# A change to a kernel

A Trainium2 kernel in raw Bass for eight cores. Each change is traced through the code before it is run; then its result is given, and at the end why.

## The inputs

From the reference program:

~~~python
D_MODEL = 1024
BATCH = 8
SEQ = 4096
DEPTH = 2
N_MIXERS = 2
D_FF = 2816
NORM_EPS = 1e-6
GLA_HEADS = 4
GLA_DK = D_MODEL // 2
GLA_DV = D_MODEL
GLA_HEAD_K = GLA_DK // GLA_HEADS
GLA_HEAD_V = GLA_DV // GLA_HEADS
GLA_GATE_RANK = 16
GLA_TAU = 16.0
GLA_CHUNK = 64
GLA_IN = 2 * GLA_DK + 2 * GLA_DV + GLA_GATE_RANK
DIFF_HEADS = 8
DIFF_HEAD_DIM = D_MODEL // (2 * DIFF_HEADS)
DIFF_V_DIM = 2 * DIFF_HEAD_DIM
DIFF_IN = 3 * D_MODEL
Q_BLOCK = 128
kernel_name = "hybrid_gla_diffattn_macaron"
def setup_inputs(seed: int = 0) -> dict:
    key = jax.random.key(seed)
    ks = iter(jax.random.split(key, 64))
    def w(shape, fan_in):
        return jax.random.normal(next(ks), shape, jnp.float32) * (fan_in ** -0.5)
    def gain(n):
        return 1.0 + 0.02 * jax.random.normal(next(ks), (n,), jnp.float32)
    def small(shape, s):
        return s * jax.random.normal(next(ks), shape, jnp.float32)
    inp = {"x": jax.random.normal(next(ks), (BATCH, SEQ, D_MODEL), jnp.float32)}
    inp["l0_norm_ffn1"] = gain(D_MODEL)
    inp["l0_ffn1_w_in"] = w((D_MODEL, 2 * D_FF), D_MODEL)
    inp["l0_ffn1_w_down"] = w((D_FF, D_MODEL), D_FF)
    inp["l0_norm_mix"] = gain(D_MODEL)
    inp["l0_gla_w_in"] = w((D_MODEL, GLA_IN), D_MODEL)
    inp["l0_gla_w_gate2"] = w((GLA_GATE_RANK, GLA_DK), GLA_GATE_RANK)
    inp["l0_gla_b_gate2"] = small((GLA_DK,), 0.1)
    inp["l0_gla_norm_out"] = gain(GLA_HEAD_V)
    inp["l0_gla_w_out"] = w((GLA_DV, D_MODEL), GLA_DV)
    inp["l0_norm_ffn2"] = gain(D_MODEL)
    inp["l0_ffn2_w_in"] = w((D_MODEL, 2 * D_FF), D_MODEL)
    inp["l0_ffn2_w_down"] = w((D_FF, D_MODEL), D_FF)
    inp["l1_norm_ffn1"] = gain(D_MODEL)
    inp["l1_ffn1_w_in"] = w((D_MODEL, 2 * D_FF), D_MODEL)
    inp["l1_ffn1_w_down"] = w((D_FF, D_MODEL), D_FF)
    inp["l1_norm_mix"] = gain(D_MODEL)
    inp["l1_diff_w_in"] = w((D_MODEL, DIFF_IN), D_MODEL)
    inp["l1_diff_lambda_q1"] = small((DIFF_HEAD_DIM,), 0.1)
    inp["l1_diff_lambda_k1"] = small((DIFF_HEAD_DIM,), 0.1)
    inp["l1_diff_lambda_q2"] = small((DIFF_HEAD_DIM,), 0.1)
    inp["l1_diff_lambda_k2"] = small((DIFF_HEAD_DIM,), 0.1)
    inp["l1_diff_norm_out"] = gain(DIFF_V_DIM)
    inp["l1_diff_w_out"] = w((D_MODEL, D_MODEL), D_MODEL)
    inp["l1_norm_ffn2"] = gain(D_MODEL)
    inp["l1_ffn2_w_in"] = w((D_MODEL, 2 * D_FF), D_MODEL)
    inp["l1_ffn2_w_down"] = w((D_FF, D_MODEL), D_FF)
    inp["final_norm"] = gain(D_MODEL)
    return inp
~~~

## The kernel

This version passes the check below. Parts that the changes do not touch are left out, as marked.

~~~python
import numpy as np
import ml_dtypes
from collections import Counter
from contextlib import ExitStack
import concourse.bass as bass
import concourse.mybir as mybir
from concourse.bass_utils import run_bass_kernel_spmd
F32 = mybir.dt.float32
BF16 = mybir.dt.bfloat16
ALU = mybir.AluOpType
AF = mybir.ActivationFunctionType
D = 1024
SEQ = 4096
DFF = 2816
NHC = DFF // 128
KC = D // 128
TT = 512
NS = TT // 128
NT = SEQ // TT
# ... lines 20 to 25 left out
DMA_LAT = 2.0
CAST_LAT = 4.5
# ... lines 28 to 44 left out
        self.key = (self.name, self.epoch)
# ... lines 46 to 48 left out
class Tl:
    def __init__(self, name, dsem=None):
        self.name = name
        self.w = None
        self.r = []
        self.dsem = dsem
        self.dead = False
        self.wt = 0.0
        self.rt = 0.0
        self.weng = None
        self.qr = []
        self.qw = []
        self.open = False
    def idle(self):
        return not (self.qr or self.qw or self.open)
class K:
    def __init__(self, nc, stack, dry):
# ... lines 66 to 73 left out
        self.sp = Eng(self, "sp", h[4])
        self.engs = {"pe": self.pe, "act": self.act, "dve": self.dve, "pool": self.pool, "sp": self.sp}
# ... lines 76 to 78 left out
        self.live = []
        self.dfree = 0.0
        self.rows = False
        self.train = []
    def new_sem(self, name):
# ... lines 84 to 86 left out
        return self.stack.enter_context(self.nc.semaphore(f"s_{name}_{self.nsem}"))
    def dsem(self, name):
        key = ("dma", name, self.nsem)
        self.semof[key] = self.new_sem("d" + name)
        self.dcnt[key] = 0
        return key
    def tile(self, name, dma=False):
        t = Tl(name)
        if dma:
            t.dsem = self.dsem(name)
        return t
    def view(self, name, lo, hi, dsem=None):
        t = Tl(name, dsem)
        t.lo, t.hi = lo, hi
        pend = {}
        for o in list(self.live):
            if o.lo < hi and lo < o.hi:
                if not o.idle():
                    raise RuntimeError(f"view {name} over {o.name} in use")
                for d in ([o.w] if o.w else []) + o.r:
                    if pend.get(d[0], 0) < d[1]:
                        pend[d[0]] = d[1]
                t.rt = max(t.rt, o.wt, o.rt)
                self.live.remove(o)
                o.dead = True
        t.r = list(pend.items())
        self.live.append(t)
        return t
    def area_idle(self, lo, hi):
        return all(o.idle() for o in self.live if o.lo < hi and lo < o.hi)
    def _deps(self, eng, reads, writes):
        deps = {}
        for t in list(reads) + list(writes):
            if t.dead:
                raise RuntimeError(f"use of retired view {t.name}")
# ... lines 122 to 134 left out
    def _wait(self, eng, deps):
        for key, c in deps.items():
            if eng.ordered and key[0] == eng.name:
                continue
            if eng.known.get(key, 0) >= c:
                continue
            if key[0] != "dma":
                src = self.engs[key[0]]
                if key == src.key and c > src.count:
                    raise RuntimeError(f"wait on unissued inc: {eng.name} waits {key} {c} > {src.count}")
            if not self.dry:
                eng.h.wait_ge(self.semof[key], c)
            self.nwaits += 1
            eng.known[key] = c
            if key[0] != "dma":
                hk = self.engs[key[0]].hist.get((key, c))
                if hk:
                    for k2, c2 in hk.items():
                        if eng.known.get(k2, 0) < c2:
                            eng.known[k2] = c2
    def op(self, eng, fn, reads=(), writes=(), inc=True, us=0.2, rows=False):
        if eng.ordered and rows != self.rows:
            self.rows = rows
            us += MM_TURN
        st = eng.t
        for t in reads:
            if t.wt > st:
                st = t.wt
        for t in writes:
            if t.rt > st:
                st = t.rt
            if t.wt > st and not (eng.ordered and t.weng is eng):
                st = t.wt
        eng.t = st + us
        eng.busy += us
        vis = eng.t + eng.lat
        for t in reads:
            if vis > t.rt:
                t.rt = vis
        for t in writes:
            t.wt = vis
            t.weng = eng
        self.ninst += 1
        if not self.dry:
            self._wait(eng, self._deps(eng, reads, writes))
            ins = fn()
        if inc:
            if eng.count >= SEM_EPOCH and not eng.pending:
                eng.new_epoch()
            eng.count += 1
            if not self.dry:
                ins.then_inc(eng.sem, 1)
            my = (eng.key, eng.count)
            if not self.dry:
                eng.hist[my] = dict(eng.known)
            eng.pending = False
        else:
            my = (eng.key, eng.count + 1)
            eng.pending = True
        if not self.dry:
            for t in reads:
                t.r.append(my)
# ... lines 197 to 199 left out
    def dma(self, q, dst, src, pairs, us, train=False):
        assert dst.dsem is not None
        srcs = [] if src is None else (list(src) if isinstance(src, (list, tuple)) else [src])
        st = max([q.t] + [s.wt for s in srcs] + [dst.wt, dst.rt])
        ahead = self.train[-IN_FLIGHT] if train and len(self.train) >= IN_FLIGHT else None
        if ahead is not None:
            st = max(st, ahead[0])
        q.t = st + (0.6 if q is self.pool else 0.35 if q is self.act else 0.1)
        self.dfree = max(self.dfree, q.t) + us
        land = self.dfree + (CAST_LAT if q is self.pool else DMA_LAT)
        for s in srcs:
            s.rt = max(s.rt, land)
# ... lines 212 to 218 stand in the diff
        if ahead is not None and deps.get(ahead[1][0], 0) < ahead[1][1]:
            deps[ahead[1][0]] = ahead[1][1]
        self._wait(q, deps)
        sem = self.semof[dst.dsem]
        for o, i in pairs():
            q.h.dma_start(out=o, in_=i).then_inc(sem, 16)
            self.dcnt[dst.dsem] += 16
        my = (dst.dsem, self.dcnt[dst.dsem])
        for t in srcs:
            t.r.append(my)
        dst.w = my
        dst.r = []
        if train:
            self.train[-1][1] = my
class Op:
    __slots__ = ("eng", "body", "reads", "writes", "prio", "seq", "guard", "bank", "lazy")
    def __init__(self, eng, body, reads, writes, prio, seq, guard, bank, lazy):
        self.lazy = lazy
        self.eng, self.body, self.reads, self.writes = eng, body, reads, writes
        self.prio, self.seq, self.guard, self.bank = prio, seq, guard, bank
class Req:
    __slots__ = ("reads", "writes", "guard", "bank", "slots", "ctl", "alt")
    def __init__(self, reads=(), writes=(), guard=None, bank=False, slots=(), ctl=False, alt=None):
        self.reads, self.writes, self.guard = reads, writes, guard
        self.bank, self.slots, self.ctl, self.alt = bank, slots, ctl, alt
class Stream:
    def __init__(self, gen, prio, wait=0.0):
        self.gen, self.prio, self.wait = gen, prio, wait
# ... lines 247 to 256 left out
class Sched:
    def __init__(self, k, variant):
# ... lines 259 to 263 left out
        self.order = [k.pe, k.act, k.dve, k.pool, k.sp]
# ... lines 265 to 267 left out
    def post(self, eng, body, reads=(), writes=(), prio=5, guard=None, bank=False, lazy=None):
        self.seq += 1
        o = Op(eng, body, tuple(reads), tuple(writes), prio, self.seq, guard, bank, lazy)
        for t in o.reads:
            t.qr.append(o)
        for t in o.writes:
            t.qw.append(o)
        eng.ops.append(o)
        return o
    def hold(self, t):
        self.seq += 1
        o = Op(None, None, (), (t,), 0, self.seq, None, False, None)
        t.qw.append(o)
        return o
    def drop(self, o):
        for t in o.writes:
            t.qw.remove(o)
    def op_ready(self, o):
        if o.guard is not None and not o.guard():
            return None
        q = o.seq
# ... lines 289 to 296 stand in the diff
                    return None
            if t.wt > r:
                r = t.wt
        for t in o.writes:
            for x in t.qw:
                if x.seq < q:
                    return None
# ... lines 304 to 306 left out
            if t.wt > r:
                r = t.wt
            if t.rt > r:
                r = t.rt
# ... lines 311 to 317 left out
    def req_ready(self, q):
# ... lines 319 to 321 left out
        for key in q.slots:
# ... lines 323 to 327 left out
        for t in q.reads:
            if t.qw:
                return None
            if t.wt > r:
                r = t.wt
        for t in q.writes:
            if t.qw or t.qr or t.open:
                return None
            if t.rt > r:
                r = t.rt
            if t.wt > r and t.weng is not self.k.pe:
                r = t.wt
# ... lines 340 to 349 left out
    def best(self, e):
        cands = []
        for o in e.ops:
            r = self.op_ready(o)
            if r is not None:
                cands.append((r, o.prio, o.seq, o, None))
        if e is self.k.pe:
            for n, s in enumerate(self.streams):
# ... lines 358 to 360 left out
                if r is not None:
                    cands.append((r, s.prio, n, None, s))
                if s.req.alt is not None:
                    r = self.req_ready(s.req.alt)
                    if r is not None:
                        cands.append((r, LAST, n, None, s))
        if not cands:
            return None
        st = max(e.t, min(c[0] for c in cands))
        lim = st + 0.02
        cands = [c for c in cands if c[0] <= lim + (c[4].wait if c[4] and c[1] is not LAST else 0.0)]
        c = min(cands, key=lambda c: (c[1], c[0] + self.nudge(), c[2])) if len(cands) > 1 else cands[0]
        return max(st, c[0]), c
    def poll(self):
        again = True
        while again:
            again = False
            for s in list(self.streams):
# ... lines 379 to 384 left out
    def run(self):
        k = self.k
        while True:
# ... lines 388 to 395 left out
            _, e, (r, prio, n, o, s) = pick
# ... lines 397 to 413 left out
        left = [(e.name, len(e.ops)) for e in self.order if e.ops]
        if left or self.streams:
            raise RuntimeError(f"schedule stuck: {left}, {len(self.streams)} streams, t={k.pe.t}")
NRING = 15
NKV = 6
NTH = 3
NHB = 3
# ... lines 421 to 426 stand in the diff
NSLOT = W_DIFF + 16
SLOT = 2048
KVW = 512 + 4 * 130
def slot_len(sid):
    if sid < W_GLA and (sid % W_FFN) in (27, 33):
        return 1024
    if sid == W_GLA:
        return KC * GLA_R
    return SLOT
A_QT = 0
A_KV = A_QT + 8 * TT * 2
A_PT = A_KV + NKV * KVW * 2
# ... lines 439 to 447 left out
FFN_BYTES = NHC * TT * 2
WB = max(ATT_BYTES, GLA_BYTES, FFN_BYTES)
def ffn_slots(fi, part):
    b = fi * W_FFN
    return list(range(b, b + 22)) if part == "gu" else list(range(b + 22, b + 34))
def build_nc():
    wseq = program(None, None)[0]
    best = None
    for variant in range(24):
        nxt, t, _ = program(None, wseq, variant)
        if best is None or t < best[0]:
            best = (t, wseq, variant, nxt)
    _, _, variant, wseq = best
    for _ in range(2):
        nxt, t, _ = program(None, wseq, variant)
# ... lines 463 to 470 left out
def program(nc, wseq, variant=0):
# ... lines 472 to 474 left out
    PE, ACT, DVE, POOL, SP = k.pe, k.act, k.dve, k.pool, k.sp
    sc = Sched(k, variant)
    post = sc.post
# ... lines 478 to 484 left out
        def rearrange(self, p, **kw):
            return self
    fake = Fake()
    def din(name, shape, dt=F32):
        if dry:
            return fake
        return nc.dram_tensor(name, list(shape), dt, kind="ExternalInput").ap()
    x_d = din("x", [SEQ, D])
    out_d = fake if dry else nc.dram_tensor("out", [SEQ, D], F32, kind="ExternalOutput").ap()
    wpack_d = din("wpack", [NSLOT, 128, SLOT])
    ident_d = din("ident", [128, 128], BF16)
    trib_d = din("trib", [128, 128], BF16)
    mask_d = din("mask", [128, 128], BF16)
    norms_d = din("norms", [128, 7, KC])
# ... lines 499 to 504 left out
    kvc = fake if dry else nc.dram_tensor("kvc", [8, NT, 128, KVW], BF16).ap()
# ... lines 506 to 509 left out
    ident = sb("ident", [128, 128], BF16); t_ident = k.tile("ident", dma=True)
    trib = sb("trib", [128, 128], BF16); t_trib = k.tile("trib", dma=True)
    mask = sb("mask", [128, 128], BF16); t_mask = k.tile("mask", dma=True)
    norms = sb("norms", [128, 7, KC], F32); t_norms = k.tile("norms", dma=True)
# ... lines 514 to 519 left out
    t_xt = [[k.tile(f"xt{p}_{s}", dma=True) for s in range(NS)] for p in range(2)]
    hT = sb("hT", [128, 2, KC, TT], BF16)
    t_hT = [[k.tile(f"hT{p}_{s}") for s in range(NS)] for p in range(2)]
    wring = [sb(f"wring{i}", [128, SLOT], BF16) for i in range(NRING)]
    t_wring = [k.tile(f"wring{i}", dma=True) for i in range(NRING)]
    wst_sem = [k.dsem(f"wst{i}") for i in range(NRING)]
    whw_sem = [k.dsem(f"whw{i}") for i in range(NRING)]
    wsw_sem = [t.dsem for t in t_wring]
    hb = [sb(f"hb{i}", [128, D], BF16) for i in range(NHB)]
    t_hb = [k.tile(f"hb{i}") for i in range(NHB)]
    xin = sb("xin", [128, D], F32); t_xin = k.tile("xin", dma=True)
# ... lines 531 to 534 left out
    ssq = sb("ssq", [128, 2, NS, 4], F32)
    t_ssq = [[k.tile(f"ssq{p}_{s}") for s in range(NS)] for p in range(2)]
    rstd = sb("rstd", [128, 2, NS], F32)
    t_rstd = [[k.tile(f"rstd{p}_{s}") for s in range(NS)] for p in range(2)]
# ... lines 539 to 541 left out
    dec = sb("dec", [128, 2, NS, 4], F32)
    t_dec = [[k.tile(f"dec{p}_{s}") for s in range(NS)] for p in range(2)]
    sml = [sb(f"sml{i}", [128, 32], F32) for i in range(2)]
    t_sml = [[k.tile(f"sml{i}_{j}") for j in range(3)] for i in range(2)]
# ... lines 546 to 550 left out
    def carve(p, lo, nbytes, dt, pattern=None, **kw):
        lo += p * WB
        ap = work[:, lo // 2:(lo + nbytes) // 2]
        if dt == F32:
            ap = ap.bitcast(F32)
        if pattern:
            ap = ap.rearrange(pattern, **kw)
        return ap
    def view(p, name, lo, hi, dsem=None):
        return k.view(name, p * WB + lo, p * WB + hi, dsem)
    def settled(p, lo, hi):
        return Req(guard=lambda: k.area_idle(p * WB + lo, p * WB + hi), ctl=True)
    psall = fake if dry else stack.enter_context(nc.psum_tensor("ps_all", [128, 8, 512], F32))
    bank = [psall[:, i, :] for i in range(8)]
    t_bank = [k.tile(f"bank{i}") for i in range(8)]
    def bank_bf(i):
        return bank[i].bitcast(BF16).rearrange("p (a b) -> p a b", a=KC)
    lock = {"own": None}
    ALL, LOW = tuple(range(8)), (0, 1)
    def pick_bank():
        bi, bt = None, 0.0
        for i in (ALL if lock["own"] is None else LOW):
# ... lines 573 to 575 left out
            v = t.rt if t.weng is PE else max(t.wt, t.rt)
# ... lines 577 to 579 left out
    def pick_group(most, until):
        c = []
        for i in (ALL if lock["own"] is None else LOW)[1:]:
            t = t_bank[i]
            if not (t.open or t.qr or t.qw):
                c.append((t.rt if t.weng is PE else max(t.wt, t.rt), i))
# ... lines 586 to 588 left out
        return [i for n, (v, i) in enumerate(c[:most]) if n == 0 or v <= until], c[0][0]
    sc.pick_bank, sc.pick_group = pick_bank, pick_group
    def opened(b):
        t_bank[b].open = True
    def closed(b):
        t_bank[b].open = False
    R_EPS_D, R_EPS_GLA, R_EPS_DIFF = D * EPS, 256 * EPS, 128 * EPS
    def load(dst, t, src, us, prio=5, q=None, after=()):
        post(q or SP, lambda: k.dma(q or SP, t, after, lambda: [(dst, src)], us), reads=after, writes=[t], prio=prio)
    def load_x(t, s, after=()):
        p = t % 2
# ... lines 600 to 612 stand in the diff
            load(d_[:], t_, s_, 0.3, 2, after=[t_wring[6]])
        load(wg2b[:], t_wg2b, wg2b_d, 0.1, 6, POOL, after=[t_wring[6]])
    def dve(fn, reads=(), writes=(), us=0.2, prio=5, guard=None):
        post(DVE, lambda: k.op(DVE, fn, reads, writes, us=us), reads, writes, prio, guard)
    def act_(fn, reads=(), writes=(), us=0.2, prio=5):
        post(ACT, lambda: k.op(ACT, fn, reads, writes, us=us), reads, writes, prio)
    def pool(fn, reads=(), writes=(), us=0.2, prio=5):
        post(POOL, lambda: k.op(POOL, fn, reads, writes, us=us), reads, writes, prio)
    dve(lambda: nc.vector.memset(cst[:, 0:4], -0.5), writes=[t_cst])
    dve(lambda: nc.vector.memset(cst[:, 5:6], 1.0), writes=[t_cst])
    def scale_const(ap, t, v, us=0.3, prio=6):
        dve(lambda: nc.vector.tensor_scalar(out=ap, in0=ap, scalar1=v, scalar2=None, op0=ALU.mult),
            reads=[t], writes=[t], us=us, prio=prio)
    act_(lambda: nc.scalar.activation(out=cst[:, 6:7], in_=cst[:, 0:1], func=AF.Square),
         reads=[t_cst], writes=[t_cst], us=1.5, prio=0)
    scale_const(norms[:], t_norms, float(D) ** 0.5, prio=2)
    def late_setup():
# ... lines 630 to 642 left out
                                                 axis=mybir.AxisListType.X),
                    reads=[t_lamv], writes=[t_lams], prio=7)
            lam()
        act_(lambda: nc.scalar.activation(out=lams[:, 2:4], in_=lams[:, 0:2], func=AF.Exp),
             reads=[t_lams], writes=[t_lams], prio=7)
        dve(lambda: nc.vector.scalar_tensor_tensor(out=lams[:, 4:5], in0=lams[:, 3:4], scalar=-LAMBDA_INIT,
                                                   in1=lams[:, 2:3], op0=ALU.add, op1=ALU.subtract),
# ... lines 650 to 656 stand in the diff
        return ("s", sid) if t < 2 else (t, sid)
    def ring_load(key, i):
        sid = key[1]
        ln = slot_len(sid)
        tw = t_wring[i]
        if sid in t_scr:
            def go():
                tw.dsem = whw_sem[i]
                k.dma(SP, tw, t_scr[sid], lambda: [(wring[i][:, 0:ln], wscr[sid, :, 0:ln])],
                      ln * 256 / HW_RATE, train=True)
            post(SP, go, reads=[t_scr[sid]], writes=[tw], prio=3, lazy=LAZY[0])
        else:
# ... lines 669 to 675 stand in the diff
            def go():
                tw.dsem = wsw_sem[i]
                k.dma(POOL, tw, after, lambda: [(wring[i][:, 0:ln], wpack_d[sid, :, 0:ln])], ln * 256 / SW_RATE)
                ring["went"] += 1
            post(POOL, go, reads=after, writes=[tw], prio=5, lazy=LAZY[1],
                 guard=lambda: ring["went"] == n and (not 3 * W_FFN <= sid < W_GLA or ast[0]["st"]["ld"] >= 16))
            if n < FRESH or (sid >= W_DIFF and key[0] == "s"):
                return
            ts = Tl(f"scr{sid}", wst_sem[i])
            t_scr[sid] = ts
            post(SP, lambda: k.dma(SP, ts, tw, lambda: [(wscr[sid, :, 0:ln], wring[i][:, 0:ln])],
                                   ln * 256 / HW_RATE, train=True), reads=[tw], writes=[ts], prio=4, lazy=LAZY[2])
    def ring_issue():
        if wseq is None:
            return
        while ring["free"] and ring["pos"] < len(wseq):
            key = wseq[ring["pos"]]
            ring["pos"] += 1
            i = ring["free"].pop(0)
            ring["where"][key] = i
            ring_load(key, i)
    def slot_ready(key):
        i = ring["where"].get(key)
        if i is not None:
            t = t_wring[i]
            return None if t.qw else t.wt
        if wseq is not None or len(ring["free"]) < 3:
            return None
        per = 5.2 if key[0] == "s" else 1.8
        return max(t_wring[ring["free"][0]].rt + 2.6, ring["last"] + per)
    sc.slot_ready = slot_ready
    def take(key):
        if key not in ring["where"]:
            v = slot_ready(key)
            i = ring["free"].pop(0)
            t_wring[i].wt = ring["last"] = v
            ring["where"][key] = i
        if key not in seen:
            seen.add(key)
            acq.append(key)
            ring["users"][key] = 2 if key[0] == "s" else 1
        return ring["where"][key]
    def give(key):
        ring["users"][key] -= 1
        if ring["users"][key] == 0:
            ring["free"].append(ring["where"].pop(key))
            ring_issue()
    def post_stat(p, s, of):
        def body():
            k.op(ACT, lambda: nc.scalar.activation(out=junk[:], in_=xt[:, p, s, of * 512:(of + 1) * 512],
                                                   func=AF.Square, accum_out=ssq[:, p, s, of:of + 1]),
                 reads=[t_xt[p][s]], writes=[t_junk, t_ssq[p][s]], us=0.82)
        post(ACT, body, [t_xt[p][s]], [t_junk, t_ssq[p][s]], prio=4)
    def rstd_ops(out_ap, ss_ap, eps, n, ts, tw, us):
        k.op(POOL, lambda: nc.gpsimd.tensor_scalar(out=ss_ap, in0=ss_ap, scalar1=eps, scalar2=None, op0=ALU.add),
             reads=[ts], writes=[ts], us=0.23)
        k.op(POOL, lambda: nc.gpsimd.tensor_tensor(out=out_ap, in0=ss_ap, in1=cst[:, 0:n], op=ALU.pow),
             reads=[ts, t_cst], writes=[tw], us=us)
    def post_rstd(p, s):
# ... lines 735 to 742 left out
        post(POOL, body, [t_ssq[p][s], t_cst], [t_ssq[p][s], t_rstd[p][s]], prio=1)
    def post_tr(src_fn, t_src, p, s, n_idx, hold):
        t_src = t_src if isinstance(t_src, list) else [t_src]
        def body(b):
            pt = bank_bf(b)
            for kc in range(KC):
                k.op(PE, lambda: nc.tensor.transpose(pt[:, kc, :], src_fn(kc), ident[:]),
                     reads=t_src + [t_ident], writes=[t_bank[b]], inc=(kc == KC - 1), us=MM128)
# ... lines 751 to 761 left out
    def post_norm(p, s, n_idx, src=None):
        post_rstd(p, s)
        src, t_src = src or (xt[:, p, s, :], t_xt[p][s])
        hold = sc.hold(t_hT[p][s])
        def body():
            free = [i for i in range(NHB) if t_hb[i].idle()]
            i = min(free, key=lambda i: t_hb[i].rt)
            k.op(DVE, lambda: nc.vector.tensor_scalar(out=hb[i][:], in0=src,
                                                      scalar1=rstd[:, p, s:s + 1], scalar2=None, op0=ALU.mult),
                 reads=[t_rstd[p][s], t_src], writes=[t_hb[i]], us=0.76)
            post_tr(lambda kc: hb[i][:, kc * 128:(kc + 1) * 128], t_hb[i], p, s, n_idx, hold)
        post(DVE, body, [t_rstd[p][s], t_src], (), prio=3,
# ... lines 774 to 780 left out
    def early_norm(t, s):
        p = t % 2
        r0 = t * TT + s * 128
        post(SP, lambda: k.dma(SP, t_xin, None, lambda: [(xin[:], x_d[r0:r0 + 128, :])], 1.65),
             writes=[t_xin], prio=2)
        for of in range(2):
# ... lines 787 to 790 left out
            post(ACT, body, [t_xin], [t_junk, t_ssq[p][s]], prio=4)
        post_rstd(p, s)
        def body():
            free = [i for i in range(NHB) if t_hb[i].idle()]
            i = min(free, key=lambda i: t_hb[i].rt)
# ... lines 796 to 800 left out
        post(DVE, body, [t_rstd[p][s], t_xin], (), prio=3, guard=lambda: any(t.idle() for t in t_hb))
    def early_place(t):
        p = t % 2
        for s in range(NS):
            yield Req(guard=lambda: (t, s) in early, ctl=True)
            i = early[t, s]
            t_hb[i].open = False
            post_tr(lambda kc, i=i: hb[i][:, kc * 128:(kc + 1) * 128], t_hb[i], p, s, 0, sc.hold(t_hT[p][s]))
        early[t] = True
    normed = Counter()
    out_sems = [[k.dsem(f"out{p}_{s}") for s in range(NS)] for p in range(2)]
    last_out = []
    def pipe_done(t, s, of, n_idx):
# ... lines 814 to 822 left out
        dve(lambda: nc.vector.scalar_tensor_tensor(out=xt[:, p, s, :], in0=xt[:, p, s, :],
                                                   scalar=rstd[:, p, s:s + 1], in1=gf[:],
                                                   op0=ALU.mult, op1=ALU.mult),
            reads=[t_xt[p][s], t_rstd[p][s], t_gf], writes=[t_xt[p][s]], us=1.28, prio=4)
        r0 = t * TT + s * 128
        t_out = Tl(f"o{t}_{s}", out_sems[p][s])
        post(SP, lambda: k.dma(SP, t_out, t_xt[p][s], lambda: [(out_d[r0:r0 + 128, :], xt[:, p, s, :])], 1.65),
             reads=[t_xt[p][s]], writes=[t_out], prio=4)
        last_out.append(t_out)
        if t + 2 < NT:
            load_x(t + 2, s)
    def next_th():
        free = [i for i in range(NTH) if not t_th[i].open]
        return min(free, key=lambda i: (len(t_th[i].qr) + len(t_th[i].qw), t_th[i].rt))
    def ev_gate(b, lo=0, n=TT):
        q = next_th()
        tv = th[q][:, 0:n]
        act_(lambda: nc.scalar.activation(out=tv, in_=bank[b][:, lo:lo + n], func=AF.Tanh, scale=0.5),
             reads=[t_bank[b]], writes=[t_th[q], t_bank[b]], us=0.17 + n / 1200.0, prio=1)
        dve(lambda: nc.vector.scalar_tensor_tensor(out=tv, in0=tv, scalar=1.0, in1=bank[b][:, lo:lo + n],
                                                   op0=ALU.add, op1=ALU.mult),
            reads=[t_th[q], t_bank[b]], writes=[t_th[q], t_bank[b]], us=0.15 + n / 950.0, prio=0)
        closed(b)
# ... lines 846 to 857 stand in the diff
        yield settled(area, base, base + size)
        act = f["act"] = carve(area, base, size, BF16, "p (c t) -> p c t", c=NHC)
        t_act = f["t_act"] = [view(area, f"act{c}", base + c * n0 * 2, base + (c + 1) * n0 * 2) for c in range(NHC)]
        slots = ffn_slots(fi, "gu")
        src = t_hT[p][lo0 // 128:(lo0 + n0) // 128]
        def mm(b, i, u, kc, lo, n):
            w = wring[i][:].rearrange("p (kc c) -> p kc c", kc=KC)
            k.op(PE, lambda: nc.tensor.matmul(bank[b][:, lo:lo + n], lhsT=w[:, kc, u * 128:(u + 1) * 128],
                                              rhs=hT[:, p, kc, lo:lo + n], start=(kc == 0), stop=(kc == KC - 1)),
                 reads=[t_wring[i]] + t_hT[p][lo // 128:(lo + n) // 128], writes=[t_bank[b]], inc=(kc == KC - 1),
                 us=MM512 * n / 512)
        held = {}
        def evict(c, u, b):
            if u == 0:
                q = held[c] = ev_gate(b, lo0, n0)
                t_th[q].open = True
                return
            q = held.pop(c)
            dve(lambda: nc.vector.tensor_tensor(out=act[:, c, :], in0=bank[b][:, lo0:lo0 + n0], in1=th[q][:, 0:n0],
                                                op=ALU.mult),
                reads=[t_th[q], t_bank[b]], writes=[t_act[c], t_bank[b]], us=0.15 + n0 / 950.0, prio=0)
            closed(b)
# ... lines 880 to 886 stand in the diff
            for (c, u), b in zip(units, bs):
                key = f["key"](slots[c])
                yield Req(reads=t_hT[p][lo // 128:(lo + n) // 128], slots=(key,) if lo == lo0 else ())
                i = take(key)
                for kc in range(KC):
                    mm(b, i, u, kc, lo, n)
                if lo + n == lo0 + n0:
                    evict(c, u, b)
        for c, u in units[len(bs):]:
            if (c, u) == (NHC - 6, 0) and "hook" in f:
                f.pop("hook")()
            key = f["key"](slots[c])
            b = yield Req(reads=src, slots=(key,), bank=True)
            i = take(key)
            opened(b)
            for kc in range(4):
                mm(b, i, u, kc, lo0, n0)
            yield Req()
            for kc in range(4, 8):
                mm(b, i, u, kc, lo0, n0)
            evict(c, u, b)
    def ffn_down(t, fi, n_idx, f):
        p = t % 2
        act, t_act = f["act"], f["t_act"]
        slots = ffn_slots(fi, "down")
        for of in range(2):
            for s in f["ss"]:
                b = None
                c0 = s * 128 - f["lo"]
                end = s == f["ss"][-1]
                for j in range(6):
                    key = f["key"](slots[of * 6 + j])
                    cs = range(4 * j, min(NHC, 4 * j + 4))
                    v = yield Req(reads=[t_act[c] for c in cs], slots=(key,), bank=(j == 0))
# ... lines 921 to 924 left out
                    for c in cs:
                        k.op(PE, lambda: nc.tensor.matmul(bank[b][:], lhsT=act[:, c, c0:c0 + 128],
                                                          rhs=wring[i][:, (c % 4) * 512:(c % 4 + 1) * 512],
# ... lines 928 to 932 left out
                def ev(b=b, s=s, of=of):
                    dve(lambda: nc.vector.scalar_tensor_tensor(out=xt[:, p, s, of * 512:(of + 1) * 512],
# ... lines 935 to 937 left out
                        reads=[t_bank[b], t_xt[p][s]], writes=[t_xt[p][s], t_bank[b]], us=0.69, prio=0)
# ... lines 939 to 941 left out
    def feat_unit(t, key, cc, b, kcs=range(KC)):
        p = t % 2
        i = take(key)
        w = wring[i][:].rearrange("p (kc c) -> p kc c", kc=KC)
        for kc in kcs:
            k.op(PE, lambda: nc.tensor.matmul(bank[b][:], lhsT=w[:, kc, cc * 128:(cc + 1) * 128],
                                              rhs=hT[:, p, kc, :], start=(kc == 0), stop=(kc == KC - 1)),
                 reads=[t_wring[i]] + t_hT[p], writes=[t_bank[b]], inc=(kc == KC - 1), us=MM512)
    def feat_proj(t, sids, consumer, first=0):
        p = t % 2
        for c in range(first, 2 * len(sids)):
            key = wkey(t, sids[c // 2])
            b = yield Req(reads=t_hT[p], slots=(key,), bank=True)
            opened(b)
            feat_unit(t, key, c % 2, b, range(4))
            yield Req()
# ... lines 958 to 964 left out
        for hf, ss, tag in passes or [(hf, range(NS), None) for hf in range(2)]:
# ... lines 966 to 1007 left out
        key = wkey(t, W_GLA)
# ... lines 1009 to 1063 left out
    def gla_proj(t):
# ... lines 1065 to 1079 left out
        bs = yield Req(reads=t_hT[p], slots=(wkey(t, W_GLA + 1),), bank=4)
# ... lines 1081 to 1089 left out
        yield Req(guard=lambda: g["b"] == NS, ctl=True)
# ... lines 1091 to 1100 left out
        g.update(qd=qd, t_qd=t_qd, ki=ki, t_ki=t_ki)
# ... lines 1102 to 1110 left out
        g.update(vv=vv, t_vv=t_vv, sr=sr, t_sr=t_sr)
# ... lines 1112 to 1125 left out
    def gla_core(t):
# ... lines 1127 to 1157 left out
        def S2(s):
# ... lines 1159 to 1184 left out
            for j in range(2):
                b = yield Req(reads=[t_kt[am], t_vv[s][j]], bank=True)
# ... lines 1187 to 1204 left out
        for s in range(NS):
            if s + 1 < NS:
                yield from S1(s + 1)
            yield from S2(s)
    def gla_fin(t):
        p = t % 2
        g = gst[t]
        for n in range(2 * NS):
            s, j = n // 2, n % 2
            yield Req(guard=lambda: g["o"] > n and g["r"] >= 4 * j + s + 1, ctl=True)
            sr, t_sr, osb, to = g["sr"], g["t_sr"], g["osb"][n % 3], g["t_osb"][n % 3]
            def norm(s=s, j=j, osb=osb, to=to, m=gsm[n % 2], tm=t_gsm[n % 2]):
                for h in range(2):
                    def sq(h=h):
                        act_(lambda: nc.scalar.activation(out=junk[:, 0:256], in_=osb[:, h, :],
# ... lines 1220 to 1222 left out
                post(POOL, lambda: rstd_ops(m[:, 4:6], m[:, 0:2], R_EPS_GLA, 2, tm, tm, 0.71),
# ... lines 1224 to 1233 left out
            if j == 1:
                def tr(s=s):
                    hold = sc.hold(t_hT[p][s])
                    post_tr(lambda kc: sr[:, s, kc * 128:(kc + 1) * 128], t_sr[s], p, s, None, hold)
                tr()
                g["tr"] += 1
    kst_sem = [[k.dsem(f"kst{p}_{i}") for i in range(8)] for p in range(2)]
    vst_sem = [[[k.dsem(f"vst{p}_{i}_{h}") for h in range(4)] for i in range(2)] for p in range(2)]
    kv_sem = [[k.dsem(f"kv{p}_{i}") for i in range(NKV)] for p in range(2)]
    t_kc, t_vc = {}, {}
    ast = {}
    def diff_proj(t):
        p = t % 2
        yield settled(p, 0, ATT_BYTES)
        qT = carve(p, A_QT, 8 * TT * 2, BF16, "p (h t) -> p h t", h=8)
        t_qT = [view(p, f"qT{h}", A_QT + h * TT * 2, A_QT + (h + 1) * TT * 2) for h in range(8)]
        VB = 4 * 4 * 130 * 2
        vst = [carve(p, A_PT + i * VB, VB, BF16, "p (h s c) -> p h s c", h=4, s=4) for i in range(2)]
        vst_flat = [carve(p, A_PT + i * VB, VB, BF16, "p (h c) -> p h c", h=4) for i in range(2)]
        t_vst = [view(p, f"vst{i}", A_PT + i * VB, A_PT + (i + 1) * VB) for i in range(2)]
        kv = [carve(p, A_KV + i * KVW * 2, KVW * 2, BF16) for i in range(NKV)]
        t_kv = [view(p, f"kv{i}", A_KV + i * KVW * 2, A_KV + (i + 1) * KVW * 2, dsem=kv_sem[p][i])
# ... lines 1256 to 1262 stand in the diff
                if (h, b) not in t_kc or (h, b) not in t_vc:
                    break
                n = st["ld"] % NKV
                st["ld"] += 1
                def go(n=n, h=h, b=b):
                    k.dma(SP, t_kv[n], [t_kc[h, b], t_vc[h, b]], lambda: [(kv[n][:, :], kvc[h, b, :, :])], 1.1)
                post(SP, go, [t_kc[h, b], t_vc[h, b]], [t_kv[n]], prio=2)
        kv_issue()
        ast[t] = dict(qT=qT, t_qT=t_qT, kv=kv, t_kv=t_kv, its=its, st=st, kv_issue=kv_issue)
        for i in range(2):
# ... lines 1273 to 1284 stand in the diff
                        post(ACT, lambda: k.dma(ACT, tv, t_vst[hf],
                                               lambda: [(kvc[h, t, :, 512:KVW], vst_flat[hf][:, hh, :])], 0.7),
                             [t_vst[hf]], [tv], prio=2)
                    st_()
        def q_cons(c, b):
            st["q"] += 1
# ... lines 1291 to 1296 stand in the diff
            post(ACT, lambda: k.dma(ACT, tk, t_qT[c], lambda: [(kvc[c, t, :, 0:512], qT[:, c, :])], 0.7),
                 [t_qT[c]], [tk], prio=2)
            kv_issue()
        yield from tok_proj(t, [W_DIFF + 8 + j for j in range(4)], v_cons)
        yield from feat_proj(t, [W_DIFF + 4 + j for j in range(4)], k_cons)
        ast[t]["kids"] = Stream(attention(t), (1, 2))
        sc.streams.append(ast[t]["kids"])
        yield from feat_proj(t, [W_DIFF + j for j in range(4)], q_cons)
    def att_its(t):
        its = []
        for g in range(2):
            for h in range(8):
                u = []
                for b in range(t + 1):
# ... lines 1311 to 1314 left out
                    for n, (kb, dg) in enumerate(prs):
                        u.append(dict(g=g, h=h, b=b, kb=kb, diag=dg, kvf=(n == 0), kvl=(n == len(prs) - 1),
# ... lines 1317 to 1321 left out
    def attention(t):
        p = t % 2
        a = ast[t]
        qT, t_qT, kv, t_kv, its, st = a["qT"], a["t_qT"], a["kv"], a["t_kv"], a["its"], a["st"]
        yield settled(p, A_PT, ATT_BYTES)
        yield Req(guard=lambda: lock["own"] is None and st["ld"] > 0 and st["q"] > 0, ctl=True)
        me = ("att", t)
        lock["own"] = me
        pT = [carve(p, A_PT + i * 2048, 2048, BF16, "p (m q) -> p m q", m=2) for i in range(3)]
        t_pT = [view(p, f"pT{i}", A_PT + i * 2048, A_PT + (i + 1) * 2048) for i in range(3)]
        osb = [carve(p, A_OSB + i * 2080, 2080, F32, "p (j m c) -> p j m c", j=2, m=2) for i in range(2)]
        t_osb = [view(p, f"osb{i}", A_OSB + i * 2080, A_OSB + (i + 1) * 2080) for i in range(2)]
        og = carve(p, A_OG, 4096, BF16, "p (j c) -> p j c", j=2)
        t_og = [view(p, f"dog{j}", A_OG + j * 2048, A_OG + (j + 1) * 2048) for j in range(2)]
# ... lines 1336 to 1339 left out
        def exps(n):
# ... lines 1341 to 1343 left out
            act_(lambda: nc.scalar.activation(out=pT[pi][:, :, 0:ncol], in_=psall[:, b0:b0 + 2, 0:ncol],
# ... lines 1345 to 1354 left out
            st["nqk"] = n + 1
        def qk(n):
# ... lines 1357 to 1361 left out
            for kk in range(2):
                for m in range(2):
# ... lines 1364 to 1366 left out
                    k.op(PE, lambda: nc.tensor.matmul(psall[:, b0 + m, kk * 256:kk * 256 + w], lhsT=lhs,
                                                      rhs=qT[m * 64:(m + 1) * 64, h, qs:qs + w],
                                                      start=True, stop=True),
                         reads=[t_kv[ki], t_qT[h]], writes=[t_bank[b0 + m]], inc=(kk == 1),
# ... lines 1371 to 1396 left out
        def pv_gen():
            un = -1
            for n in range(N):
# ... lines 1400 to 1405 left out
                for kk in range(2):
                    for j in range(2):
# ... lines 1408 to 1414 left out
                        for m in range(2):
                            v = kv[ki][:, 512 + (it["kb"] + kk) * 130:512 + (it["kb"] + kk) * 130 + 129]
                            k.op(PE, lambda: nc.tensor.matmul(obv[j][:, m, 0:129], lhsT=pT[pi][:, m, c0:c0 + 128],
                                                              rhs=v, start=(it["first"] and kk == 0 and m == 0),
                                                              stop=(lastj and m == 1), skip_group_check=True),
                                 reads=[t_pT[pi], t_kv[ki]], writes=[t_bank[6 + j]], inc=(m == 1), us=MM128)
                st["npv"] = n + 1
                if late_exp and n + 1 >= late_exp[0] - 2:
                    exps(late_exp.pop())
                if it["kvl"]:
                    st["rel"] += 1
# ... lines 1426 to 1429 left out
            lock["own"] = None
        soon = (0, 0) if t < 3 else (4, 3)
        def fin(un):
# ... lines 1433 to 1446 left out
            post(DVE, small, [to, t_lams], [ts[0], ts[1]], prio=soon[1])
# ... lines 1448 to 1457 left out
            for j in range(2):
                def sq(j=j):
                    act_(lambda: nc.scalar.activation(out=junk[:, 0:128], in_=o[:, j, 0, 0:128], func=AF.Square,
# ... lines 1461 to 1463 left out
            post(POOL, lambda: rstd_ops(sm[:, 12:14], sm[:, 8:10], R_EPS_DIFF, 2, ts[2], ts[2], 0.71),
# ... lines 1465 to 1472 left out
            if h == 7:
                g = un // 8
                for j in range(2):
                    def tr(j=j):
                        hold = sc.hold(t_hT[p][2 * g + j])
                        post_tr(lambda kc: og[:, j, kc * 128:(kc + 1) * 128], t_og[j], p, 2 * g + j, None, hold)
                        st["tr"] += 1
                    tr()
# ... lines 1481 to 1483 left out
        yield Req(guard=lambda: all(s.done for s in kids), ctl=True)
    marks = []
    def mark(t, name):
        marks.append((t, name, k.pe.t))
    main = {}
    def urgent(t, on):
        if t in main:
            main[t].prio = (1, 2 + t) if on else base_prio(t)
    late = set()
    def base_prio(t):
        return (2, t + (2 if t in late else 0))
    def tile_gen(t):
        mark(t, "ffn0")
# ... lines 1497 to 1503 stand in the diff
        yield from gla_proj(t)
        mark(t, "gout")
        yield from out_proj(t, [W_GLA + 13 + j for j in range(4)], 2, lambda s: gst[t]["tr"] > s)
        mark(t, "ffn1")
        yield from ffn_gu(t, 1, f)
        yield from ffn_down(t, 1, 3, f)
        mark(t, "ffn2")
# ... lines 1511 to 1515 left out
        if t == NT - 1:
            sc.streams.append(Stream(tail_gen(t, 0), (2, t + 2)))
# ... lines 1518 to 1522 left out
        yield from out_proj(t, [W_DIFF + 12 + j for j in range(4)], 5, lambda s: ast[t]["st"]["tr"] > s,
# ... lines 1524 to 1528 left out
        if t + 2 < NT:
            for s in range(2, NS):
                early_norm(t + 2, s)
            sc.streams.append(Stream(early_place(t + 2), (1, 2)))
# ... lines 1533 to 1536 left out
    def tail_gen(t, g):
        f = half(t, g)
        yield from out_proj(t, [W_DIFF + 12 + j for j in range(4)], 5, lambda s: ast[t]["st"]["tr"] > s, (g,))
# ... lines 1540 to 1543 left out
    def start(t):
        s = Stream(tile_gen(t), (2, t))
        main[t] = s
        sc.streams.append(s)
    for t in range(2):
        for s in range(NS):
# ... lines 1550 to 1563 left out
def _consts():
# ... lines 1565 to 1567 left out
    return {"ident": bf(np.eye(128)), "trib": bf(np.where(s <= t, -1.0 / 16.0, 0.0)),
# ... lines 1569 to 1571 left out
def pack_weights(f):
    w = np.zeros((NSLOT, 128, SLOT), np.float32)
# ... lines 1574 to 1586 left out
        for of in range(2):
# ... lines 1588 to 1590 left out
        for hf in range(2):
# ... lines 1592 to 1631 left out
~~~

## The check

Each version is built for the chip and then run in the instruction-level simulator with its race detector on. The run must end, and the outputs must be finite and agree with the reference within bounds. A version can fail by a data race, a semaphore race, a deadlock, NaN or inf, wrong values, a read of memory that it has not written, or a refusal by the build. The simulator fills memory that was never written with NaN and refuses most reads of bytes that still belong to an earlier tile.

## Change 1, to the kernel above

~~~diff
--- before.py
+++ after.py
@@ -212,7 +212,7 @@
         dst.wt = land
         dst.weng = None
         if train:
-            self.train.append([land, None])
+            self.train.append([land, None, q.t])
         if self.dry:
             return
         deps = self._deps(q, srcs, [dst])
@@ -289,8 +289,10 @@
         r = 0.0
         if o.lazy is not None:
             r = self.k.dfree - o.lazy
-            if o.eng is self.k.sp and len(self.k.train) >= IN_FLIGHT:
-                r = max(r, self.k.train[-IN_FLIGHT][0])
+            if o.eng is self.k.sp and self.k.train:
+                r = max(r, self.k.train[-1][2] + SPACING)
+                if len(self.k.train) >= IN_FLIGHT:
+                    r = max(r, self.k.train[-IN_FLIGHT][0])
         for t in o.reads:
             for x in t.qw:
                 if x.seq < q:
@@ -421,6 +423,7 @@
 FRESH = 12
 LAZY = (4.0, 3.0, 1.5)
 IN_FLIGHT = 4
+SPACING = 2.6
 W_FFN = 34
 W_GLA = 4 * W_FFN
 W_DIFF = W_GLA + 17
@@ -600,13 +603,17 @@
         r0 = t * TT + s * 128
         post(SP, lambda: k.dma(SP, t_xt[p][s], after, lambda: [(xt[:, p, s, :], x_d[r0:r0 + 128, :])], 1.65),
              reads=after, writes=[t_xt[p][s]], prio=1)
+    stg = [carve(q, FFN_BYTES, SLOT * 4, F32) for q in range(2)]
+    t_stg = [view(q, f"stg{q}", FFN_BYTES, FFN_BYTES + SLOT * 4, dsem=k.dsem(f"stg{q}")) for q in range(2)]
+    load_x(0, 0)
+    load(ident[:], t_ident, ident_d, 0.1, 1)
+    load(norms[:], t_norms, norms_d, 0.1, 1)
+    load(stg[0], t_stg[0], wpack_d[0, :, :], 3.3, 1)
+    for s in range(1, NS):
+        load_x(0, s)
+    load(stg[1], t_stg[1], wpack_d[1, :, :], 3.3, 1)
     for s in range(NS):
-        load_x(0, s)
-        if s == 0:
-            load(ident[:], t_ident, ident_d, 0.1, 1)
-            load(norms[:], t_norms, norms_d, 0.1, 1)
-    for s in range(NS):
-        load_x(1, s, [t_xt[1][s - 1] if s else t_xt[0][3]])
+        load_x(1, s, [t_xt[1][s - 2] if s > 1 else t_xt[0][2 + s]])
     def load_consts():
         for d_, t_, s_ in ((mask, t_mask, mask_d), (trib, t_trib, trib_d), (ggout, t_ggout, ggout_d),
                            (lamv, t_lamv, lam_d), (dgout, t_dgout, dgout_d), (gf, t_gf, gfin_d)):
@@ -650,7 +657,7 @@
             reads=[t_lams], writes=[t_lams], prio=7)
     t_scr = {}
     ring = {"free": list(range(NRING)), "where": {}, "users": {}, "pos": 0, "last": 6.0, "cast": 0, "went": 0}
-    begin = [t_xt[0][2], t_xt[0][3]]
+    begin = {2: t_xt[0][2], 3: t_xt[0][3]}
     acq = []
     seen = set()
     def wkey(t, sid):
@@ -669,7 +676,12 @@
             n = ring["cast"]
             ring["cast"] += 1
             after = []
-            if n < len(begin):
+            if n < len(stg):
+                act_(lambda: nc.scalar.copy(out=wring[i][:, 0:ln], in_=stg[n][:, 0:ln]),
+                     reads=[t_stg[n]], writes=[tw], us=1.9, prio=1)
+                ring["went"] += 1
+                return
+            if n in begin:
                 after = [begin[n]]
             elif n < NRING:
                 after = [t_wring[n - 2]]
@@ -846,12 +858,12 @@
         return q
     def whole(t):
         return dict(lo=0, n=TT, area=t % 2, base=0, key=lambda sid: wkey(t, sid), ss=range(NS),
-                    parts=((0, 256), (256, 128), (384, 128)))
+                    parts=((0, 256), (256, 128), (384, 128)), most=4)
     def half(t, g):
         tag = t + 200 if g == 0 else t
         return dict(lo=256 * g, n=256, area=(t + 1 - g) % 2, base=FFN_BYTES if g == 0 else 0,
                     key=lambda sid: (tag, sid), ss=(2 * g, 2 * g + 1),
-                    parts=((256 * g, 128), (256 * g + 128, 128)))
+                    parts=((256 * g, 128), (256 * g + 128, 128)), most=4)
     def ffn_gu(t, fi, f):
         p, lo0, n0, area, base = t % 2, f["lo"], f["n"], f["area"], f["base"]
         size = NHC * n0 * 2
@@ -880,7 +892,7 @@
             t_th[q].open = False
             give(f["key"](slots[c]))
         units = [(c, u) for c in range(NHC) for u in range(2)]
-        bs = yield Req(reads=src[0:f["parts"][0][1] // 128], slots=(f["key"](slots[0]),), bank=4)
+        bs = yield Req(reads=src[0:f["parts"][0][1] // 128], slots=(f["key"](slots[0]),), bank=f["most"])
         for b in bs:
             opened(b)
         for lo, n in f["parts"]:
@@ -1256,7 +1268,9 @@
                 for i in range(NKV)]
         its = att_its(t)
         blks = [(it["h"], it["b"]) for it in its if it["kvf"]]
-        st = {"ld": 0, "rel": 0, "nqk": 0, "npv": 0, "cur": -1, "q": 0, "tr": 0}
+        own = NKV if t == 0 else 0
+        kvall = carve(p, A_KV, NKV * KVW * 2, BF16, "p (n w) -> p n w", n=NKV)
+        st = {"ld": own, "rel": 0, "nqk": 0, "npv": 0, "cur": -1, "q": 0, "tr": 0}
         def kv_issue():
             while st["ld"] < len(blks) and st["ld"] < st["rel"] + NKV:
                 h, b = blks[st["ld"]]
@@ -1273,12 +1287,21 @@
             def ones(i=i):
                 dve(lambda: nc.vector.memset(vst[i][:, :, :, 128:130], 1.0), writes=[t_vst[i]], us=0.2)
             ones()
+        if own:
+            dve(lambda: nc.vector.memset(kvall[:, :, 512:KVW].rearrange("p n (s c) -> p n s c", s=4)[:, :, :, 128:130],
+                                         1.0), writes=t_kv, us=0.2)
         def v_cons(hf, s, b):
-            act_(lambda: nc.scalar.copy(out=vst[hf][:, :, s, 0:128],
-                                        in_=bank[b].rearrange("p (h c) -> p h c", h=4)),
-                 reads=[t_bank[b]], writes=[t_vst[hf], t_bank[b]], us=0.59, prio=1)
+            n = min(4, max(0, own - 4 * hf))
+            src = bank[b].rearrange("p (h c) -> p h c", h=4)
+            if n:
+                act_(lambda: nc.scalar.copy(out=kvall[:, 4 * hf:4 * hf + n, 512 + s * 130:512 + s * 130 + 128],
+                                            in_=src[:, 0:n, :]),
+                     reads=[t_bank[b]], writes=t_kv[4 * hf:4 * hf + n] + [t_bank[b]], us=0.17 + n * 0.105, prio=1)
+            if n < 4:
+                act_(lambda: nc.scalar.copy(out=vst[hf][:, n:4, s, 0:128], in_=src[:, n:4, :]),
+                     reads=[t_bank[b]], writes=[t_vst[hf], t_bank[b]], us=0.17 + (4 - n) * 0.105, prio=1)
             if s == NS - 1:
-                for hh in range(4):
+                for hh in range(n, 4):
                     def st_(hh=hh):
                         h = hf * 4 + hh
                         tv = t_vc[h, t] = Tl(f"vc{h}_{t}", vst_sem[p][hf][hh])
@@ -1291,6 +1314,13 @@
             dve(lambda: nc.vector.tensor_copy(out=qT[:, c, :], in_=bank[b][:]),
                 reads=[t_bank[b]], writes=[t_qT[c], t_bank[b]], us=0.69, prio=0)
         def k_cons(c, b):
+            if c < own:
+                act_(lambda: nc.scalar.copy(out=kvall[:, c, 0:512], in_=bank[b][:]),
+                     reads=[t_bank[b]], writes=[t_kv[c], t_bank[b]], us=0.59, prio=1)
+                tk = t_kc[c, t] = t_vc[c, t] = Tl(f"kc{c}_{t}", kst_sem[p][c])
+                post(ACT, lambda: k.dma(ACT, tk, t_kv[c], lambda: [(kvc[c, t, :, :], kvall[:, c, :])], 1.1),
+                     [t_kv[c]], [tk], prio=2)
+                return
             act_(lambda: nc.scalar.copy(out=qT[:, c, :], in_=bank[b][:]),
                  reads=[t_bank[b]], writes=[t_qT[c], t_bank[b]], us=0.59, prio=1)
             tk = t_kc[c, t] = Tl(f"kc{c}_{t}", kst_sem[p][c])
@@ -1497,7 +1527,10 @@
         f = whole(t)
         if t > 1:
             yield Req(guard=lambda: t in early, ctl=True)
+        if t == 0:
+            f.update(parts=tuple((i * 128, 128) for i in range(NS)), most=2)
         yield from ffn_gu(t, 0, f)
+        f.update(parts=whole(t)["parts"], most=4)
         sc.streams.append(Stream(gate_pre(t), (1, 2 + t)))
         yield from ffn_down(t, 0, 1, f)
         mark(t, "gproj")
~~~

### Trace

1. Hunks in order.
- `train` entries gain `q.t`, and `op_ready` reads `train[-1][2] + SPACING` for lazy SP operations.
- `stg`/`t_stg`: two fp32 views in `work` at FFN_BYTES, one per area, with one new semaphore each. They are loaded from `wpack_d[0]` and `wpack_d[1]`, and the x loads are reordered.
- `begin` becomes a dict, and casts 0 and 1 become ACT copies into `wring`.
- `whole`/`half` gain `most`, used as the `bank=` count.
- Tile 0 attention: `own = 6`, `kvall` aliases the six kv slots, a memset writes the ones columns, and `v_cons`/`k_cons` write kv directly.
- Tile 0's first FFN uses four parts of 128 and `most=2`.

2. Train list. The append happens before `ahead[1][0]` is read, but `ahead` was taken earlier as a list object. `self.train[-1][1] = my` still indexes the pair's slot 1. Both printed readers use indices 0, 1 and 2 of a three-element list. SPACING only raises a finite ready time, so no operation becomes unready for ever.

3. Staging space. FFN_BYTES = 22·512·2 = 22528, and 2048·4 = 8192 more ends at 30720. ATT_BYTES covers at least 8192 + 12384 + 3·2048 + 2·2080 + 4096 = 34976, so WB exceeds 30720. `carve` slices 4096 bf16 and bitcasts to 2048 fp32, which matches `wpack_d[0, :, :]` of width SLOT = 2048. The DMA goes fp32 to fp32 on SP, so no cast is asked of HWDGE; the Trainium skill's DMA page ties casts to SWDGE.

4. Does something take the staging bytes early? Tile 0 and tile 1 FFN views cover [0, 22528) of their area, ending exactly where staging starts. Later GLA and attention users go through `settled(...)`, where printed, which demands `area_idle`, and `view` copies the old `w` and `r` into `t.r`. The copy is in `t_stg.qr` once the ring is issued. The first ring call is left out, but the first FFN cannot run without its slots. No early retirement is visible.

5. Does stg[n] hold the right slot? Cast 0 and cast 1 carry whatever `wseq[0]` and `wseq[1]` are. Tile 0 and tile 1 both use key `("s", sid)`, and each generator takes `slots[c]` with c rising from 0. `acq` records first uses, so sid 0 is first. sid 1 follows, because no generator reaches sid 2 before sid 1. Both have `slot_len` 2048. Contents agree.

6. Ring bookkeeping. For n = 0 and 1, `went` goes to 1 and then 2 at issue, so cast 2's guard `went == 2` opens. The skipped scratch store was already skipped by `n < FRESH`. Cast 2 waits on xt[0][2], cast 3 on xt[0][3], and cast 4 on t_wring[2]. Each is posted earlier, so no loop arises. The ACT copy writes `tw` through `k.op`, leaving `w` as an ACT count. A later DMA to the same slot takes that through `_deps` and uses its own semaphore from 0. The lambda's `i`, `n` and `ln` are locals of the `ring_load` call.

7. x loads. Tile 1: s = 0 after xt[0][2], s = 1 after xt[0][3], s = 2 after xt[1][0], s = 3 after xt[1][1]. All of these are written earlier in posting order. Closed.

8. Tile 0's FFN: `most=2`, parts (0,128) … (384,128). Units (0,0) and (0,1) use slot 0 in two banks, or one if only one is free; `zip` and `units[len(bs):]` handle both. Does `start=True` in part 2 damage part 1? Per the PSUM page of the Trainium skill, the flag clears bits over the bank, not data. Each part runs kc 0..7 before the next part opens in that bank, so part 1 is finished and stays. `evict` runs only when lo + n = 512. `f.update` restores the old parts before the second use. The lines that consume an integer `bank` are left out, but `pick_group(most, until)` is parametric.

9. kvall layout. Slot i starts at A_KV + i·1032·2 in both `kv[i]` and `kvall[:, i, :]`. V block s sits at 512 + 130s for 128 columns. `pv_gen` reads 512 + kb·130 for 129 columns, so column 128 must be 1.0. The memset writes columns 128:130 of each of 4 blocks in 6 slots: 520 = 4·130, three free dims of 6, 4, 2. All read bytes have a writer.

10. v_cons trips. hf = 0: n = 4, heads 0..3 go to kvall and nothing goes to vst; `range(4, 4)` stores nothing. hf = 1: n = 2, heads 4 and 5 go to kvall[:, 4:6] and banks' heads 2, 3 go to vst[1]; hh 2, 3 store heads 6, 7. For t ≥ 1, n = 0 and the old path runs entire. The two ACT reads of one bank both name `t_bank[b]`. Their outputs are bf16 in SBUF, so the PSUM narrow-write rule does not apply.

11. k_cons trips. c = 0..5: K goes into kvall[:, c, 0:512], then one store of the full row to `kvc[c, 0]`. The V copies and the memset were posted earlier with `t_kv[c]` as a write, so the store has a later seq and waits on them. c = 6, 7 take the old qT path. `t_kc` and `t_vc` name the same tile for c < 6; the loader reads it twice, which only duplicates a dependency.

12. Does skipping `kv_issue` in the early return starve anything? blks for t = 0 has 16 entries, heads 0..7 twice. ld = 6, so the next is head 6 into slot 0, allowed when rel ≥ 1. By then head 6's tiles exist from c = 6. Head 0 of the second pass is entry 8 in slot 2, read from `kvc[0, 0]` after the full-row store. ld reaches 16 at rel = 10, which the weight guard `ld >= 16` needs. The call after `st["rel"] += 1` is in unprinted lines, yet the old version also needed it past the first six.

13. Can attention read kv before it is written, since ld is 6 at once? The attention stream is created after the V and K projections, with their consumers queued. qk and pv name `t_kv[ki]` in reads; the Req guarding them is left out, but the old code also counted `ld` at posting rather than at DMA issue. Slot 0's reload is a write of `t_kv[0]`, held behind the store's and PE's reads through `r`. A fault is not shown.

14. Semaphore reuse. Tile 0's row store and tile 2's K store both use kst_sem[0][c]. Tile 0 no longer loads that row itself for every use. However, the store reads kv bytes at 8192..20576, over which later `view`s carry its count. The second tile-0 FFN's act writes wait on it, and everything leading to tile 2's store on area 0 follows from those. The increments are ordered. kv_sem first fires at the slot's first DMA, from zero.

15. Semaphore total: the printed arrays give 15·3 + 8 + 8 + 16 + 16 + 12 plus about a dozen; two more stays under the 256 on the core, of which some are reserved, engine epochs aside.

16. Weighing: the riskiest new access is the direct kvall path with its reload and store. It is closed by `writes=t_kv[...]`, the store's `[t_kv[c]]` read and the views' inherited counts. No fault follows from any printed line, so the forecast is a pass, with residual doubt in the unprinted Req and bank-count lines.

Verdict before the run: it passes the check (chance of passing: 86 in 100).

### Result

The version failed with a data race.

~~~text
RaceCondition: Single-core race (core 0)
WRITE(sb_work) without proper synchronization with prior op READ(sb_work) that updates s_dvst0_1_3_101 to 16, but this WRITE only waited on s_dvst0_1_3_101 >= 0. The prior op is SDMA packets on HWDGE queue of Activation (qActDynamicHW) engines 0,1,2,3,4,5,6,7,8,9,10,11,12,13,14,15 (#0 on engine 0).
Prior Instruction I-8371 : ACT DMACopy out=[dt.bfloat16@kvc_set+7397888:[[1032, 128], [1, 520]]] in=[dt.bfloat16@sb_work_set+13928:[[34976, 128], [1, 520]]] queue=qActDynamicHW mode=Copy oob_is_err=True cce_op=AluOpType.bypass single_packet=False ant_dge_precooked=True  update:S[s_dvst0_1_3_101]+=16
Current Instruction I-8552 : DVE TensorCopy out=[dt.float32@sb_work_set+6680:[[17488, 128], [130, 4], [1, 129]]] in=[dt.float32@ps_all_set+3072:[[4096, 128], [256, 4], [1, 129]]]  update:S[s_dve0_3]++1
~~~

## Trying a fix

The prior read is head 7's V store for tile 0, bytes 27856 to 28896 of `vst[1]` (24736 to 28896). The current write fills `osb[0]`, 26720 to 28800. `t_pT[2]` (24672 to 26720) is viewed first; `self.live.remove(o)` retires all of `vst[1]`, so `osb[0]` inherits nothing from it. Previously, head 0's kv load waited on a K store queued behind that V store on the ACT rings, where a later packet's write follows an earlier packet's read; the load carried that order to PE and DVE. Setting `"ld": own` and filling `kvall` directly removes that load. A repair can keep the uncovered remainder's counts. `view` serves every partial overlap, `stg` included; reordering the views would only move the loss, since `pT[2]`, `osb[0]` and `osb[1]` all cross `vst[1]`.

~~~diff
--- before.py
+++ after.py
@@ -110,4 +110,11 @@
                 self.live.remove(o)
                 o.dead = True
+                for a, z in ((o.lo, lo), (hi, o.hi)):
+                    if a < z:
+                        rest = Tl(o.name)
+                        rest.lo, rest.hi = a, z
+                        rest.w, rest.r = o.w, list(o.r)
+                        rest.wt, rest.rt = o.wt, o.rt
+                        self.live.append(rest)
         t.r = list(pend.items())
         self.live.append(t)
~~~

`osb[0]` and `osb[1]` now inherit the counts of all `vst[1]` stores, so the DVE copy waits for `s_dvst0_1_3_101` to reach 16. The remainders are idle and disjoint, so `area_idle` still opens, and they name only increments already issued, so no wait loop arises. No bytes or semaphores are added. Their times can shift the schedule, and a second fault in the direct kv path could have been hidden; that is the main doubt. Chance of passing: 84 in 100.

The patched version passed the check.

The pass confirms the repair: the ends of a half-covered view keep their counts, so both `osb` views inherit the V stores. This cures the fault and keeps change 1 whole. Each end carries its whole tile's counts, so `osb[1]` also inherits head 6's store, which touches none of its bytes. The earlier K-store chain rests partly on left-out lines, and no run tested it. The kv load was not its only arm: K of head 0 was staged in `qT[:, 0, :]`, so the DVE copy in `q_cons` that overwrites those bytes had to wait for the same K store. The early return in `k_cons` removes that wait as well. The patched version was not run on a chip.

## Why change 1 failed

The rule is that an ACT or DVE write must be ordered after every earlier DMA read and write of its bytes, by its own wait or through a chain, whichever view those were made through. `view` lost the counts for `osb` in the passing kernel too, where likely the waits on head 0's K store kept the order. On a chip nothing else printed orders the two; the Trainium skill's DMA page makes the full semaphore count the proof that a DMA is done. Late packets would store wrong V for head 7.

The trace in hindsight. Step 4 went wrong: "`view` copies the old `w` and `r` into `t.r`". That holds only for the first new view touching an old one; a second, neighbouring view gets nothing. Step 16 rested the pass on "the views' inherited counts".

No step laid `pT` and `osb` over `vst`, though step 3 had the sizes of `pT` and `osb`, and `VB` = 4·4·130·2 = 4160 is printed: 20576 + 4160 = 24736 lies inside `pT2`, and `vst[1]` reaches past 26720. Step 13 asked whether attention reads kv too early, but never listed which waits vanished with the six SP loads and with the six K copies through `qT`.

Two of step 14's reasons fail too, but its conclusion that the increments are ordered does not need them: the second-pass kv loads of heads 0 to 5 read the stored rows and so wait for the row stores. In the failing version `act8` at 8192 to 9216 would retire `kv0` whole, so `act9` would inherit nothing from it; the patched version keeps the rest. The FFN after attention is also not tile 0's second, since `mark(t, "ffn2")` already precedes attention.

To carry over. When a change removes operations from a dependency chain, DMA loads or copies alike, list what their waits ordered by accident. Where memory is re-carved, check that an old region straddling several new ones passes each pending access to every new region that shares its bytes.
